# A change to a kernel

A Trainium2 kernel in raw Bass. Each change is traced through the code before it is run; then its result is given, and at the end why.

## The inputs

From the reference program:

~~~python
D_MODEL = 1024
BATCH = 1
SEQ = 256
DEPTH = 2
D_FF = 2816
CHUNK = 128
A_GROUPS = 4
A_GROUP_CH = 128
A_HALF = A_GROUPS * A_GROUP_CH
N_HEADS = 8
HEAD_DIM = 64
ATT_W = N_HEADS * HEAD_DIM
IDX_HEADS = 8
IDX_DIM = 64
TOPK_MAX = 256
Q_BLOCK = 128
ROPE_THETA = 10000.0
EPS = 1e-6
SPLIT_SIZES = (A_HALF, A_HALF, ATT_W, ATT_W, ATT_W, IDX_HEADS * IDX_DIM, IDX_DIM, IDX_HEADS, D_MODEL, D_MODEL)
SPLIT_POINTS = tuple(int(v) for v in np.cumsum(SPLIT_SIZES)[:-1])
N_IN = int(sum(SPLIT_SIZES))
N_HEADS_2 = 4
BRANCH_WIDTH = N_HEADS_2 * HEAD_DIM
N_BRANCHES = 4
RMS_EPS = 1e-6
DSW_PATTERNS = ((128, 1), (512, 4), (2048, 16))
MLA_Q_RANK = 192
MLA_KV_RANK = 128
MLA_NOPE_DIM = 64
MLA_ROPE_DIM = 32
MLA_V_DIM = 64
NSA_CMP_BLOCK = 32
NSA_CMP_STRIDE = 16
NSA_CMP_HIDDEN = 128
NSA_SEL_BLOCK = 64
NSA_TOP_N = 16
NSA_WINDOW = 512
NSA_KV_DIM = 64
NSA_FORCE_SCORE = 1e9
N_ALIBI_HEADS = 8
D_IN = sum(w for _, w in IN_SPLITS)
_drawn_inputs = setup_inputs
def setup_inputs(seed=0):
    out = dict(first_inputs(seed))
    for name, value in second_inputs(seed + 1).items():
        if name != "x":
            out[name + "_2"] = value
    return out
def setup_inputs(seed=0):
    import zlib
    import numpy as np
    out = dict(_drawn_inputs(seed))
    spreads = {}
    factors = {'b_gate': 7.769,
     'gmlp_ln_g': 4.687,
     'gmlp_ln_b': 8.0,
     'mla_q_norm_2': 8.0,
     'mla_kv_norm_2': 7.045,
     'nsa_pos_2': 4.08,
     'nsa_b1_2': 8.0,
     'nsa_b2_2': 8.0,
     'b_merge_2': 8.0}
    for name, (base, spread) in spreads.items():
        noise = np.random.default_rng([zlib.crc32(name.encode()), seed]).standard_normal(out[name].shape)
        drawn = base * np.exp(spread * noise) if base else spread * noise
        out[name] = __import__('jax').numpy.asarray(drawn.astype(out[name].dtype))
    for name, factor in factors.items():
        out[name] = (out[name] * factor).astype(out[name].dtype)
    return out
~~~

## The kernel

This version passes the check below. Parts that the changes do not touch are left out, as marked.

~~~python
from contextlib import ExitStack
import numpy as np
import concourse.bass as bass
from concourse import mybir
ALU = mybir.AluOpType
ACT = mybir.ActivationFunctionType
AX = mybir.AxisListType
F32 = mybir.dt.float32
F16 = mybir.dt.float16
BF16 = mybir.dt.bfloat16
P = 128
D = 1024
T = 256
TT = T // P
DEPTH = 2
DK = D // P
FF = 2816
FK = FF // P
EPS = 1e-6
NEG = -1e30
TAKEN = -3e38
PACK = 384
HD = 64
BW = 256
TOPK = 64
NCMP = 15
HALVES = ((0, P), (P, PACK))
# ... lines 28 to 38 stand in the diff
        if s in FFNS:
            for j in range(FK):
                out += [((s, "gate", j), DK, P, "split", (s, "gate", j)), ((s, "up", j), DK, P, "split", (s, "up", j))]
            out += [((s, "down", n), FK, P, "flow", (s, "down", n)) for n in range(DK)]
        elif s in MIX_A:
# ... lines 44 to 53 left out
        elif s in MIX_B:
# ... lines 55 to 77 left out
    for key, kt, width, kind, end in weight_pieces():
# ... lines 79 to 92 left out
PLACE, SIZE, SPLIT, LAST = lay_chunks()
# ... lines 94 to 102 left out
        elif s in MIX_A:
# ... lines 104 to 107 left out
        elif s in MIX_B:
# ... lines 109 to 133 left out
DVE_TAKES = {
    "A": ROPED_A,
    "B": [("cq", 0), ("ckv", 0), ("rk", 0), ("ag", 0), ("ag", 1), ("cmp", 0), ("cg", 0), ("cg", 1), ("bg", 0), ("bk", 0),
          ("bk", 1), ("bk", 2), ("bk", 3), ("bq", 0), ("bq", 1), ("bq", 2), ("bq", 3), ("bg", 1), ("dg", 0), ("dg", 1),
# ... lines 138 to 143 stand in the diff
        out[name] = (at, at + w)
        at += w
    return out, at
CONST, NCONST = sections([
# ... lines 148 to 154 stand in the diff
class Signal:
    def __init__(self, nc, ctx, name, keys):
        self.sem = ctx.enter_context(nc.semaphore(name))
        self.keys = list(keys)
# ... lines 159 to 161 left out
    def by(self, key):
        assert self.keys[self.n] == key, (self.sem.name, self.keys[self.n], key)
        self.n += 1
        return self.sem
    def at(self, key):
        return self.sem, self.count[key]
# ... lines 168 to 174 left out
def build(nc, x_in, w_in, par_in, gm_in, const_in, out):
    ctx = ExitStack()
    with ctx:
        def sb(name, shape, dtype=F32):
            return ctx.enter_context(nc.sbuf_tensor(name, shape, dtype))
        def signal(name, keys):
            return Signal(nc, ctx, name, keys)
        ring = sb("ring", [P, SLOTS, SLOT])
        w_high = ring[:, :, :].bitcast(BF16).rearrange("p s (n two) -> p s n two", two=2)[:, :, :, 1]
        w_low = sb("w_low", [P, SLOTS, SLOT], F16)
        xT = sb("xT", [P, DK, T])
        hP = sb("hP", [P, DK, 2, T], F16)
# ... lines 187 to 192 stand in the diff
        sq = sb("sq", [P, 2, T])
        acc = sb("acc", [P, T])
        diag = sb("diag", [P, T])
        rcol = sb("rcol", [P, 2, TT])
        WORK = 21380
        work = sb("work", [P, WORK])
        ps = ctx.enter_context(nc.psum_tensor("ps", [P, 8, 512], F32))
        def area(at, *shape):
            n = int(np.prod(shape))
            assert at + n <= WORK, (at, n)
            v = work[:, at:at + n]
            if len(shape) == 2:
                v = v.rearrange("p (a b) -> p a b", a=shape[0])
            if len(shape) == 3:
                v = v.rearrange("p (a b c) -> p a b c", a=shape[0], b=shape[1])
            return v, at + n
# ... lines 209 to 211 left out
        def const(name, h=None):
            a, b = CONST[name]
            v = con[:, a:b]
            return v if h is None else v.rearrange("p (h n) -> p h n", h=h)
        def param(name):
            a, b = PAR[name]
            return par[:, a:b]
# ... lines 219 to 221 left out
        hidden, e = pairs(0, FK)
# ... lines 223 to 245 left out
        stick_log, _ = area(shared, 4, PACK)
        a_qkT, e = area(e, 4, T)
        c_qkT, e = area(e, 4, T)
        zP, _ = pairs(e - 8 * T, DK)
# ... lines 250 to 275 left out
        e = max(e, after_z2)
# ... lines 277 to 282 stand in the diff
        con_landed = ctx.enter_context(nc.semaphore("con_landed"))
# ... lines 284 to 288 left out
        norms = STAGES
# ... lines 290 to 309 stand in the diff
        hid_high = signal("hid_high", [(s, j) for s in FFNS for j in range(FK)])
        hid_low = signal("hid_low", [(s, j) for s in FFNS for j in range(FK)])
        mixers = [s for s in STAGES if s in MIX_A + MIX_B]
# ... lines 313 to 380 left out
        with nc.Block() as block:
            @block.sync
            def _(sp):
# ... lines 384 to 393 left out
                for c in range(NCHUNK):
# ... lines 395 to 398 left out
                    if c == PLACE["F2", "gate", 8][0][0]:
                        sp.wait_ge(*done.at(("A0", "out", DK - 1)))
                        sp.dma_start(gm[:, :], gm_in[1]).then_inc(gm_landed, 16)
                    chunk(c)
                for n in range(DK):
                    sp.wait_ge(*last_out.at(n))
                    sp.dma_start(out[:, n, :], outs[:, n, :]).then_inc(written, 16)
                sp.wait_ge(written, 16 * DK)
            @block.gpsimd
            def _(pool):
# ... lines 409 to 418 left out
            def _(pe):
                seen = set()
                def weights(c, a, b):
                    for h in range(a // HALF, (b - 1) // HALF + 1):
                        if (c, h) not in seen:
                            seen.add((c, h))
                            pe.wait_ge(*split.at((c, h)))
# ... lines 426 to 442 stand in the diff
                def tile_tok(bank, key, piece, t, n):
                    for k in range(DK):
                        c, a = PLACE[piece][k]
                        weights(c, a, a + n)
                        slot, at_rest = c % SLOTS, (lambda part: hP[:, k, part, t * P:t * P + P])
                        nc.tensor.matmul(bank, at_rest(0), w_high[:, slot, a:a + n], start=(k == 0), stop=False)
                        nc.tensor.matmul(bank, at_rest(0), w_low[:, slot, a:a + n], start=False, stop=False)
                        mm = nc.tensor.matmul(bank, at_rest(1), w_high[:, slot, a:a + n], start=False, stop=(k == DK - 1))
# ... lines 451 to 482 stand in the diff
                        b = 2 * (j % 4)
                        if j >= 4:
                            pe.wait_ge(*silu_done.at((s, j - 4)))
                        tile(ps[:, b, 0:T], (s, "gate", j), DK, h_part)
# ... lines 487 to 506 stand in the diff
                            nc.tensor.matmul(ps[:, 4 + h + i, 0:P], q(h + i)[:, 0:P], k(h + i)[:, 0:P], start=True, stop=True)
                        for i in range(2):
                            mm = nc.tensor.matmul(ps[:, 4 + h + i, P:PACK], q(h + i)[:, P:T], k(h + i)[:, 0:T],
                                                  start=True, stop=True)
                    mm.then_inc(scores_ready.by((s, u)), 1)
                def turn(s, u):
                    pe.wait_ge(*probs_ready.at((s, u)))
                    for h in range(4):
                        for a in range(0, PACK, P):
                            mm = nc.tensor.transpose(ps[:, 4 + h, a:a + P], probs[:, h, a:a + P], const("ident"))
                    mm.then_inc(turned.by((s, u)), 1)
                def mix_values(v):
                    for h in range(4):
                        o = HD * (h % 2)
                        nc.tensor.matmul(ps[o:o + HD, 4 + h // 2, 0:T], v(0, h), probsT[:, h, 0:T], start=True, stop=False)
                        mm = nc.tensor.matmul(ps[o:o + HD, 4 + h // 2, P:T], v(1, h), probsT[:, h, T:PACK],
# ... lines 523 to 604 left out
                def mixer_b(s):
# ... lines 606 to 614 left out
                    def gemm(kind, n):
# ... lines 616 to 656 left out
                        elif kind == "hid":
                            pe.wait_ge(*blk_low.at(s))
                            for k in range(16):
                                ks = slice(k * NCMP, (k + 1) * NCMP)
                                mm = parts(ps[:, b, 0:NCMP], (s, "w1", n), k, 0, P, lambda part: blkP[:, n, part, ks], k == 0, k == 15)
                            mm.then_inc(done.by(end), 1)
                        elif kind == "kcmp":
                            pe.wait_ge(*taken(s, ("hid", 0)))
                            nc.tensor.matmul(ps[:, b, 0:NCMP], ring[:, whole(w2), 0:P], cmp_hid[:, 0, :],
                                             start=True, stop=True).then_inc(done.by(end), 1)
                        elif kind == "vcmp":
                            pe.wait_ge(*taken(s, ("hid", 1)))
                            nc.tensor.matmul(ps[0:NCMP, b, 0:HD], cmp_hid[:, 1, :], ring[:, whole(w2), P:P + HD],
                                             start=True, stop=True).then_inc(done.by(end), 1)
# ... lines 671 to 674 left out
                    def merge(br, n):
# ... lines 676 to 688 left out
                        elif br < 3:
                            pe.wait_ge(*merged.at((s, (p - 2) // DK, (p - 2) % DK)))
                        if n == 0:
# ... lines 692 to 699 stand in the diff
                    gemm("ag", 1)
# ... lines 701 to 734 left out
                    for h in range(4):
                        for t in range(TT):
                            a = (h // 2 * TT + t) * NCMP
                            mm = nc.tensor.matmul(ps[:, 4 + h % 2, a:a + NCMP], head(c_qkT, 0, h)[:, t * P:t * P + P],
# ... lines 739 to 742 left out
                    for h in range(4):
                        for t in range(TT):
                            a = (h * TT + t) * NCMP
                            mm = nc.tensor.transpose(ps[0:NCMP, 6 + h // 2, (h % 2 * TT + t) * P:(h % 2 * TT + t + 1) * P],
# ... lines 747 to 750 left out
                    for h in range(4):
                        o = HD * (h % 2)
                        mm = nc.tensor.matmul(ps[o:o + HD, 4 + h // 2, 0:T], v_cmp[0:NCMP, :], cmp_pT[0:NCMP, h, :],
                                              start=True, stop=True)
                    mm.then_inc(cmp_mixed.by(s), 1)
# ... lines 756 to 758 left out
                    for h in range(4):
                        q, k = head(d_qkT, 0, h), head(d_qkT, 2, h)
                        nc.tensor.matmul(ps[:, 4 + h, 0:T], k[:, 0:P], q, start=True, stop=True)
                        mm = nc.tensor.matmul(ps[:, 4 + h, T:PACK], k[:, P:T], q[:, P:T], start=True, stop=True)
                    mm.then_inc(stick_scores.by(s), 1)
# ... lines 764 to 766 left out
                    for h in range(4):
# ... lines 768 to 770 left out
                        mm = nc.tensor.matmul(ps[:, 4 + h, P:T], ones[:, :], sp_h[:, T:PACK], start=False, stop=True)
                    mm.then_inc(stick_sums.by(s), 1)
# ... lines 773 to 779 left out
                pe.wait_ge(*set_up.at("memory"))
# ... lines 781 to 787 stand in the diff
                        mixer_a(s)
                    elif s in MIX_B:
                        mixer_b(s)
# ... lines 791 to 819 stand in the diff
                        act.wait_ge(*done.at((s, "gate", j)))
# ... lines 821 to 824 left out
                        nc.scalar.activation(hidden[:, j, 0, :], ps[:, b + 1, 0:T], ACT.Copy).then_inc(hid_high.by((s, j)), 1)
                def exps(s, u):
                    act.wait_ge(*shifts_ready.at((s, u)))
                    for h in range(4):
                        for t, (a, b) in enumerate(HALVES):
                            ins = nc.scalar.activation(ps[:, 4 + h, a:b], ps[:, 4 + h, a:b], ACT.Exp,
                                                       bias=negmax[:, t, h:h + 1], accum_out=sums[:, t, h:h + 1])
                    ins.then_inc(exps_ready.by((s, u)), 1)
                def copy_turned(s, u):
                    act.wait_ge(*turned.at((s, u)))
                    nc.scalar.activation(probsT[:, :, :], ps[:, 4:8, 0:PACK], ACT.Copy).then_inc(turned_copied.by((s, u)), 1)
                def z_parts(s, n, z, bank):
                    act.wait_ge(*z_raw.at((s, n)))
                    nc.scalar.activation(z[:, n, 0, :], ps[:, bank, 0:T], ACT.Copy).then_inc(z_high.by((s, n)), 1)
                def mixer_a(s):
                    idx_scale = 64 ** -0.5 * 8 ** -0.5
                    def swap(kind, n):
                        b = BANK_A[kind, n]
                        act.wait_ge(*done.at((s, kind, n)))
# ... lines 844 to 912 left out
                def mixer_b(s):
# ... lines 914 to 1031 left out
                    nc.scalar.activation(cmp_pT[0:NCMP, :, :].rearrange("p (b h) t -> p b (h t)", b=2), ps[0:NCMP, 6:8, :],
                                         ACT.Copy).then_inc(cmp_copied.by(s), 1)
# ... lines 1034 to 1039 left out
                    nc.scalar.activation(ps[:, 4:8, 0:PACK], ps[:, 4:8, 0:PACK], ACT.Ln, bias=1.0).then_inc(stick_ln.by(s), 1)
# ... lines 1041 to 1051 left out
                            z_parts(s, n - 1, zP, 5 + 2 * ((n - 1) % 2))
# ... lines 1053 to 1059 stand in the diff
                        mixer_a(s)
                    elif s in MIX_B:
                        mixer_b(s)
# ... lines 1063 to 1109 stand in the diff
                        dve.wait_ge(*done.at((s, "up", j)))
                        dve.wait_ge(*silu_done.at((s, j)))
                        nc.vector.tensor_tensor(ps[:, b, 0:T], sig[:, j % 4, :], ps[:, b, 0:T], ALU.mult
                                                ).then_inc(hid_raw.by((s, j)), 1)
# ... lines 1114 to 1132 stand in the diff
                    nc.vector.tensor_tensor(ps[rows, bank, T:2 * T], ps[rows, bank, T:2 * T], sin, ALU.mult
# ... lines 1134 to 1253 left out
                def mixer_b(s):
# ... lines 1255 to 1289 left out
                    def y_parts(i):
                        u = "abcd"[i]
                        dve.wait_ge(*y_high.at((s, u)))
                        nc.vector.tensor_tensor(yP[:, 2 * i:2 * i + 2, 1, :], ps[:, 4:6, 0:T], yP[:, 2 * i:2 * i + 2, 0, :],
                                                ALU.subtract).then_inc(y_low.by((s, u)), 1)
# ... lines 1295 to 1298 left out
                    def merge(br, n):
                        p = DK * br + n
                        b = PAIR_B[p] + 1
                        dve.wait_ge(*done.at((s, "prod", br, n)))
# ... lines 1303 to 1315 left out
                    def z_parts(n):
                        b = 5 + 2 * (n % 2)
                        dve.wait_ge(*z_high.at((s, n)))
                        nc.vector.tensor_tensor(zP[:, n, 1, :], ps[:, b, 0:T], zP[:, n, 0, :], ALU.subtract
                                                ).then_inc(z_low.by((s, n)), 1)
                    def latent_low(j, kind, rows, latent):
# ... lines 1322 to 1327 stand in the diff
                    latent_low(1, "ckv", P, ckvP[:, 0, :, :])
# ... lines 1329 to 1337 left out
                    nc.vector.reciprocal(lat_r, lat_std).then_inc(lat_rooted.by(s), 1)
# ... lines 1339 to 1351 left out
                    nc.vector.tensor_tensor(blkP[:, :, 1, :], blk, blkP[:, :, 0, :], ALU.subtract).then_inc(blk_low.by(s), 1)
# ... lines 1353 to 1433 left out
                nc.vector.memset(ones[:, :], 1.0)
# ... lines 1435 to 1450 stand in the diff
                        mixer_a(s)
                    elif s in MIX_B:
# ... lines 1453 to 1494 left out
def vec(v):
    return v.reshape(-1, P).T
# ... lines 1497 to 1502 left out
        gu, down = a[name + "_w_gu"][l], a[name + "_w_down"][l]
# ... lines 1504 to 1507 left out
            out[s, "down", n] = tiles(down[:, P * n:P * n + P])
    s, w, at = MIX_A[l], a["w_in"][l], 0
    for kind, n, each in (("u", 4, P), ("va", 2, BW), ("q", 4, P), ("k", 4, P), ("v", 2, BW), ("qi", 4, P), ("ki", 1, HD),
                          ("wi", 1, 8), ("ga", DK, P), ("gb", DK, P)):
# ... lines 1512 to 1516 left out
    for kind, m in (("pa", a["w_pa"][l]), ("pb", a["w_pb"][l]), ("out", a["w_out"][l])):
# ... lines 1518 to 1524 left out
    w, at, cols = a["w_in_2"][l], 0, {}
# ... lines 1526 to 1528 left out
        cols[name] = w[:, at:at + n]
# ... lines 1530 to 1534 left out
    for kind in ("aq", "ak", "ag", "qc", "cg", "bg", "dq", "dk", "dg"):
# ... lines 1536 to 1562 left out
    for key, kt, width, _, _ in weight_pieces():
        m = pieces.pop(key)
        assert m.shape == (P, kt * width), (key, m.shape)
        for k, (c, at) in enumerate(PLACE[key]):
# ... lines 1567 to 1569 left out
def lay_out_params(a):
    gains = {"F0": a["ffn1_norm"][0], "A0": a["mix_norm"][0], "F1": a["ffn2_norm"][0], "F2": a["ffn1_norm"][1],
# ... lines 1572 to 1578 stand in the diff
    par = np.concatenate(cols, axis=1)
    assert par.shape[1] == NPAR
# ... lines 1581 to 1598 left out
~~~

## The check

Each version is built for the chip and then run in the instruction-level simulator with its race detector on. The run must end, and the outputs must be finite and agree with the reference within bounds. A version can fail by a data race, a semaphore race, a deadlock, NaN or inf, wrong values, a read of memory that it has not written, or a refusal by the build. The simulator fills memory that was never written with NaN and refuses most reads of bytes that still belong to an earlier tile.

## Change 1, to the kernel above

~~~diff
--- before.py
+++ after.py
@@ -28,11 +28,16 @@
 SLOTS = 6
 SLOT = 2048
 HALF = 1024
-STAGES = ("F0", "A0", "F1", "F2", "A1", "F3", "N1", "B0", "B1", "N2")
+STAGES = ("F0", "A0", "F1", "F2", "A1", "F3", "B0", "B1", "N2")
 PREV = dict(zip(STAGES, (None,) + STAGES[:-1]))
 FFNS = ("F0", "F1", "F2", "F3")
 MIX_A = ("A0", "A1")
 MIX_B = ("B0", "B1")
+HEAD = {s: DK if s == "F0" else 6 if PREV[s] in FFNS else 4 for s in STAGES}
+STREAMS = {s: 2 if s == "B0" else 1 for s in STAGES}
+RAW_BANK = (5, 7)
+ROOT_BANK = (6, 4)
+LATE_BANK = {4: 1, 5: 2, 6: 3, 7: 4}
 def weight_pieces():
     out = []
     for s in STAGES:
@@ -138,6 +143,14 @@
           ("vcmp", 0)]}
 UNITS_B = ("a", "s", "w", "b")
 UNITS_A = (0, 1)
+def half_keys(s):
+    return ([(s, n, 2) for n in range(HEAD[s])] + [(s, n, t) for t in range(TT) for n in range(HEAD[s], DK)])
+def half_of(s, n, t):
+    return (s, n, 2 if n < HEAD[s] else t)
+def span(t):
+    return slice(0, T) if t == 2 else slice(t * P, t * P + P)
+def after(s):
+    return STAGES[STAGES.index(s) + 1]
 def sections(widths):
     at, out = 0, {}
     for name, w in widths:
@@ -148,7 +161,7 @@
     ("ident", P), ("cos64", T), ("sin64", T), ("cos32", T), ("sin32", T),
     ("causal", PACK), ("alibi_a", 4 * PACK), ("alibi_c", 4 * PACK), ("alibi_cmp", 4 * TT * NCMP),
     ("upto", P), ("before", PACK), ("later", P)])
-PAR, NPAR = sections([("g_" + s, DK) for s in STAGES]
+PAR, NPAR = sections([("g_" + s, DK) for s in STAGES + ("N1",)]
                      + [("b_gate", DEPTH * 2 * DK), ("b_merge", DEPTH * 4 * DK), ("g_q", DEPTH * 2), ("g_kv", DEPTH),
                         ("b1", DEPTH * 2), ("b2_k", DEPTH), ("pos", DEPTH * 32), ("b2_v", DEPTH * HD)])
 GM, NGM = sections([("ln_g", 512), ("ln_b", 512), ("b_s", 512), ("w_s", 512)])
@@ -187,6 +200,9 @@
         con = sb("con", [P, NCONST])
         par = sb("par", [P, NPAR])
         gm = sb("gm", [P, NGM])
+        both_gains = sb("both_gains", [P, DK])
+        small_eps = sb("small_eps", [P, TT])
+        rcol_n = sb("rcol_n", [P, 2, TT])
         half_bias = sb("half_bias", [P, DEPTH * 6 * DK])
         ones = sb("ones", [P, P])
         eps = sb("eps", [P, 2])
@@ -277,6 +293,8 @@
         rope_b2, _ = area(e, 4, T)
         cmp_pT, e = area(e, 4, T)
         outs, _ = area(0, DK, T)
+        sq_n, e = area(16384, 2, T)
+        acc_n, _ = area(e, T)
         x_landed = [ctx.enter_context(nc.semaphore(f"x_landed{i}")) for i in range(4)]
         par_landed = ctx.enter_context(nc.semaphore("par_landed"))
         ident_landed = ctx.enter_context(nc.semaphore("ident_landed"))
@@ -290,20 +308,28 @@
         split = signal("split", [(c, h) for c in range(NCHUNK) if SPLIT[c] for h in range(2) if SIZE[c] > HALF * h])
         done = signal("done", tile_order())
         chunk_done = signal("chunk_done", [c for c in range(NCHUNK) if LAST[c][1]])
-        x_done = signal("x_done", [(s, n) for s in STAGES[:-1] for n in range(DK)])
+        x_done = signal("x_done", [k for s in STAGES[1:] for k in half_keys(s)])
+        half_done = signal("half_done", [(s, n) for s in STAGES[:-1] for n in range(HEAD[after(s)], DK)])
         set_up = signal("set_up", ["memory"])
         halved = signal("halved", ["bias"])
-        squared = signal("squared", [(s, n) for s in norms for n in range(DK)])
-        summed = signal("summed", [(s, n) for s in norms for n in range(1, DK - 1)])
-        stat_done = signal("stat_done", norms)
-        rooted = signal("rooted", norms)
-        inverted = signal("inverted", norms)
-        diag_made = signal("diag_made", [(s, t) for s in norms for t in range(TT)])
-        spread = signal("spread", norms)
-        inner = [s for s in norms if s not in ("N1", "N2")]
-        normed = signal("normed", [(s, k) for s in inner for k in range(DK)])
-        high = signal("high", [(s, k) for s in inner for k in range(DK)])
-        low = signal("low", [(s, k) for s in inner for k in range(DK)])
+        squared = signal("squared", [k + (i,) for s in norms for k in half_keys(s) for i in range(STREAMS[s])])
+        summed = signal("summed", [k + (i,) for s in norms for k in half_keys(s) if 0 < k[1] < DK - 1 for i in range(STREAMS[s])])
+        by_half = [(s, t) for s in norms for t in range(TT)]
+        stat_done = signal("stat_done", by_half)
+        offset = signal("offset", [("B0", t) for t in range(TT)])
+        rooted = signal("rooted", by_half)
+        inverted = signal("inverted", by_half)
+        diag_made = signal("diag_made", by_half)
+        spread = signal("spread", by_half)
+        rooted_n = signal("rooted_n", ["N1"])
+        inverted_n = signal("inverted_n", ["N1"])
+        diag_n = signal("diag_n", ["N1"])
+        spread_n = signal("spread_n", ["N1"])
+        x_normed = signal("x_normed", range(DK))
+        inner = [s for s in norms if s != "N2"]
+        normed = signal("normed", [(s, k, t) for s in inner for t in range(TT) for k in range(DK)])
+        high = signal("high", [(s, k, t) for s in inner for t in range(TT) for k in range(DK)])
+        low = signal("low", [(s, k, t) for s in inner for t in range(TT) for k in range(DK)])
         last_out = signal("last_out", range(DK))
         silu_done = signal("silu_done", [(s, j) for s in FFNS for j in range(FK)])
         hid_raw = signal("hid_raw", [(s, j) for s in FFNS for j in range(FK)])
@@ -426,17 +452,18 @@
                 def whole(c):
                     pe.wait_ge(*chunk_landed(c))
                     return c % SLOTS
-                def step(bank, key, k, kt, rhs, m=P):
+                def step(bank, key, k, kt, rhs, m=P, ends=True):
                     c, a = PLACE[key][k]
                     weights(c, a, a + m)
                     slot = c % SLOTS
                     nc.tensor.matmul(bank, w_high[:, slot, a:a + m], rhs(k, 0), start=(k == 0), stop=False)
                     nc.tensor.matmul(bank, w_high[:, slot, a:a + m], rhs(k, 1), start=False, stop=False)
                     mm = nc.tensor.matmul(bank, w_low[:, slot, a:a + m], rhs(k, 0), start=False, stop=(k == kt - 1))
-                    if k == kt - 1:
+                    if ends and k == kt - 1:
                         mm.then_inc(done.by(key), 1)
-                    elif PLACE[key][k + 1][0] != c:
+                    elif ends and PLACE[key][k + 1][0] != c:
                         mm.then_inc(chunk_done.by(c), 1)
+                    return mm
                 def tile(bank, key, kt, rhs, m=P):
                     for k in range(kt):
                         step(bank, key, k, kt, rhs, m)
@@ -451,32 +478,45 @@
                     mm.then_inc(done.by(key), 1)
                 def h_part(k, part):
                     return hP[:, k, part, :]
+                def norm_sums(s, t):
+                    b = ROOT_BANK[t]
+                    for i in range(STREAMS[s]):
+                        pe.wait_ge(*summed.at(half_of(s, DK - 2, t) + (i,)))
+                        pe.wait_ge(*squared.at(half_of(s, DK - 1, t) + (i,)))
+                        a, q = (acc, sq) if i == 0 else (acc_n, sq_n)
+                        nc.tensor.matmul(ps[:, b, T + i:T + i + 1], a[:, span(t)], ones[:, 0:1], start=True, stop=False)
+                        mm = nc.tensor.matmul(ps[:, b, T + i:T + i + 1], q[:, 1, span(t)], ones[:, 0:1], start=False, stop=True)
+                    mm.then_inc(stat_done.by((s, t)), 1)
+                def norm_spread(s, t):
+                    pe.wait_ge(*diag_made.at((s, t)))
+                    nc.tensor.matmul(ps[:, ROOT_BANK[t], 0:P], ones[:, :], diag[:, span(t)], start=True, stop=True
+                                     ).then_inc(spread.by((s, t)), 1)
                 def first_tiles(s, keys):
-                    for k in range(DK):
-                        pe.wait_ge(*low.at((s, k)))
-                        for b, key in enumerate(keys):
-                            step(ps[:, b, 0:T], key, k, DK, h_part)
-                def idle_work(n):
-                    for _ in range(n):
-                        nc.tensor.matmul(ps[:, 3, 0:T], ones[:, 0:HD].bitcast(BF16), ones[:, :].bitcast(BF16), start=True, stop=True)
-                def norm(s):
-                    if s == "B0":
-                        idle_work(40)
-                    pe.wait_ge(*summed.at((s, DK - 2)))
                     for t in range(TT):
-                        nc.tensor.matmul(ps[:, 1 + t, 0:1], acc[:, t * P:t * P + P], ones[:, 0:1], start=True, stop=False)
-                    idle_work(5)
-                    pe.wait_ge(*squared.at((s, DK - 1)))
-                    for t in range(TT):
-                        mm = nc.tensor.matmul(ps[:, 1 + t, 0:1], sq[:, 1, t * P:t * P + P], ones[:, 0:1], start=False, stop=True)
-                    mm.then_inc(stat_done.by(s), 1)
-                    idle_work(8)
-                    for t in range(TT):
-                        pe.wait_ge(*diag_made.at((s, t)))
-                        mm = nc.tensor.matmul(ps[:, 7, t * P:t * P + P], ones[:, :], diag[:, t * P:t * P + P], start=True, stop=True)
-                    mm.then_inc(spread.by(s), 1)
-                    if s in inner:
-                        idle_work(14)
+                        for k in range(DK):
+                            pe.wait_ge(*low.at((s, k, t)))
+                            for b, key in enumerate(keys):
+                                step(ps[:, b, span(t)], key, k, DK, lambda k, part: hP[:, k, part, span(t)], ends=(t == 1))
+                            if s != "F0" and t == 0 and k == 1:
+                                norm_sums(s, 1)
+                            if s != "F0" and t == 0 and k == 4:
+                                norm_spread(s, 1)
+                def last_tiles(s, kind, kt, rhs, sums_at, spread_at):
+                    nxt = after(s)
+                    for n in range(HEAD[nxt], DK):
+                        for k in range(kt):
+                            mm = step(ps[:, n, 0:P], (s, kind, n), k, kt, lambda k, part: rhs(k, part)[:, 0:P], ends=False)
+                        mm.then_inc(half_done.by((s, n)), 1)
+                    i = 0
+                    for n in range(HEAD[nxt], DK):
+                        pe.wait_ge(*x_done.at(half_of(nxt, LATE_BANK[n], 0)))
+                        for k in range(kt):
+                            step(ps[:, LATE_BANK[n], 0:P], (s, kind, n), k, kt, lambda k, part: rhs(k, part)[:, P:T])
+                            i += 1
+                            if i == sums_at:
+                                norm_sums(nxt, 0)
+                            if i == spread_at:
+                                norm_spread(nxt, 0)
                 def ffn(s):
                     first_tiles(s, [(s, "gate", 0), (s, "up", 0), (s, "gate", 1), (s, "up", 1)])
                     for j in range(2, FK):
@@ -487,20 +527,20 @@
                         if j >= 4:
                             pe.wait_ge(*hid_low.at((s, j - 4)))
                         tile(ps[:, b + 1, 0:T], (s, "up", j), DK, h_part)
-                    for n in range(DK):
+                    for n in range(HEAD[after(s)]):
                         if n < 4:
                             pe.wait_ge(*hid_low.at((s, FK - 2 + n // 2)))
                         for k in range(FK):
                             if n == 0:
                                 pe.wait_ge(*hid_low.at((s, k)))
                             step(ps[:, n, 0:T], (s, "down", n), k, FK, lambda k, part: hidden[:, k, part, :])
+                    last_tiles(s, "down", FK, lambda k, part: hidden[:, k, part, :], 8, 20)
                 def product_out(s, z):
                     for k in range(DK):
                         pe.wait_ge(*z_low.at((s, k)))
                         for n in range(4):
                             step(ps[:, n, 0:T], (s, "out", n), k, DK, lambda k, part: z[:, k, part, :])
-                    for n in range(4, DK):
-                        tile(ps[:, n, 0:T], (s, "out", n), DK, lambda k, part: z[:, k, part, :])
+                    last_tiles(s, "out", DK, lambda k, part: z[:, k, part, :], 7, 18)
                 def scores(s, u, q, k):
                     for h in range(0, 4, 2):
                         for i in range(2):
@@ -692,8 +732,13 @@
                             pe.wait_ge(*y_low.at((s, "abcd"[br])))
                         tile(ps[:, b + 1, 0:T], (s, "prod", br, n), 2, lambda k, part: yP[:, 2 * br + k, part, :])
                     first_tiles(s, [(s, "aq", 0), (s, "aq", 1), (s, "ak", 0), (s, "ak", 1)])
+                    if s == "B0":
+                        pe.wait_ge(*diag_n.at("N1"))
+                        nc.tensor.matmul(ps[:, 5, 0:T], ones[:, :], diag[:, :], start=True, stop=True).then_inc(spread_n.by("N1"), 1)
                     gemm("cq", 0), gemm("ckv", 0), gemm("rk", 0), gemm("av", 0), gemm("lat", 0), gemm("av", 1)
                     pe.wait_ge(*taken(s, ("ak", 1)))
+                    if s == "B0":
+                        pe.wait_ge(*x_normed.at(DK - 1))
                     scores(s, "a", lambda h: head(a_qkT, 0, h), lambda h: head(a_qkT, 2, h))
                     gemm("qc", 0), gemm("qc", 1), gemm("kc", 0), gemm("cvg", 0), gemm("cvg", 1), gemm("rkv", 0), gemm("ag", 0)
                     turn(s, "a")
@@ -781,7 +826,11 @@
                 for s in STAGES:
                     if s == "A0":
                         pe.wait_ge(con_landed, 16)
-                    norm(s)
+                    if s in ("F0", "N2"):
+                        for t in range(TT) if s == "F0" else (1,):
+                            norm_sums(s, t)
+                        for t in range(TT) if s == "F0" else (1,):
+                            norm_spread(s, t)
                     if s in FFNS:
                         ffn(s)
                     elif s in MIX_A:
@@ -791,29 +840,91 @@
             @block.scalar
             def _(act):
                 own = Chain(nc, ctx, act, "act_chain")
+                def square(s, n, t):
+                    if s == "F0":
+                        act.wait_ge(x_landed[n // 2], 16)
+                    else:
+                        act.wait_ge(*x_done.at((s, n, t)))
+                    for i in range(STREAMS[s]):
+                        if n >= 3:
+                            act.wait_ge(*summed.at(half_of(s, n - 2, t) + (i,)))
+                        if i == 0:
+                            ins = nc.scalar.activation(sq[:, n % 2, span(t)] if n else ps[:, 0, 0:T], xT[:, n, span(t)], ACT.Square)
+                        else:
+                            ins = nc.scalar.activation(sq_n[:, n % 2, span(t)] if n else ps[:, 0, T:2 * T], xT[:, n, span(t)],
+                                                       ACT.Square, scale=param("g_N1")[:, n:n + 1])
+                        ins.then_inc(squared.by((s, n, t, i)), 1)
+                def root(s, t):
+                    act.wait_ge(*stat_done.at((s, t)))
+                    sums_x = ps[:, ROOT_BANK[t], T:T + 1]
+                    if s == "B0":
+                        ins = nc.scalar.activation(rcol_n[:, 0, t:t + 1], sums_x, ACT.Sqrt, scale=1.0 / D, bias=eps[:, 0:1])
+                        if t == 1:
+                            ins.then_inc(rooted_n.by("N1"), 1)
+                        act.wait_ge(*offset.at((s, t)))
+                        nc.scalar.activation(rcol[:, 0, t:t + 1], ps[:, ROOT_BANK[t], T + 1:T + 2], ACT.Sqrt, scale=1.0 / D,
+                                             bias=small_eps[:, t:t + 1]).then_inc(rooted.by((s, t)), 1)
+                    else:
+                        nc.scalar.activation(rcol[:, 0, t:t + 1], sums_x, ACT.Sqrt, scale=1.0 / D, bias=eps[:, 0:1]
+                                             ).then_inc(rooted.by((s, t)), 1)
+                def diagonal(s, t):
+                    act.wait_ge(*inverted.at((s, t)))
+                    nc.scalar.activation(diag[:, span(t)], const("ident"), ACT.Copy, scale=rcol[:, 1, t:t + 1]
+                                         ).then_inc(diag_made.by((s, t)), 1)
+                def high_part(s, k, t):
+                    act.wait_ge(*normed.at((s, k, t)))
+                    nc.scalar.activation(hP[:, k, 0, span(t)], ps[:, RAW_BANK[k % 2], 0:P], ACT.Copy
+                                         ).then_inc(high.by((s, k, t)), 1)
+                def first_norm(s):
+                    for n in range(DK):
+                        square(s, n, 2)
+                    root(s, 0), root(s, 1)
+                    act.wait_ge(ident_landed, 16)
+                    diagonal(s, 0), diagonal(s, 1)
+                    for t in range(TT):
+                        for k in range(DK):
+                            high_part(s, k, t)
                 def norm(s):
                     nc.scalar.preload_act_table(ACT.Sqrt)
-                    for n in range(DK):
-                        if s == "F0":
-                            act.wait_ge(x_landed[n // 2], 16)
-                        else:
-                            act.wait_ge(*x_done.at((PREV[s], n)))
-                        if n >= 3:
-                            act.wait_ge(*summed.at((s, n - 2)))
-                        nc.scalar.activation(sq[:, n % 2, :] if n else ps[:, 0, 0:T], xT[:, n, :], ACT.Square
-                                             ).then_inc(squared.by((s, n)), 1)
-                    act.wait_ge(*stat_done.at(s))
-                    nc.scalar.activation(rcol[:, 0, :].rearrange("p (t o) -> p t o", o=1), ps[:, 1:3, 0:1], ACT.Sqrt,
-                                         scale=1.0 / D, bias=eps[:, 0:1]).then_inc(rooted.by(s), 1)
-                    if s == "F0":
-                        act.wait_ge(ident_landed, 16)
-                    act.wait_ge(*inverted.at(s))
-                    for t in range(TT):
-                        nc.scalar.activation(diag[:, t * P:t * P + P], const("ident"), ACT.Copy, scale=rcol[:, 1, t:t + 1]
-                                             ).then_inc(diag_made.by((s, t)), 1)
-                    for k in range(DK if s in inner else 0):
-                        act.wait_ge(*normed.at((s, k)))
-                        nc.scalar.activation(hP[:, k, 0, :], ps[:, 4 + k % 3, 0:T], ACT.Copy).then_inc(high.by((s, k)), 1)
+                    for n in range(HEAD[s]):
+                        square(s, n, 2)
+                    for n in range(HEAD[s], DK):
+                        square(s, n, 0)
+                    root(s, 0)
+                    if HEAD[s] == 4:
+                        square(s, 4, 1)
+                        diagonal(s, 0)
+                        square(s, 5, 1)
+                        if s == "N2":
+                            square(s, 6, 1), square(s, 7, 1)
+                            root(s, 1), diagonal(s, 1)
+                            return
+                        high_part(s, 0, 0)
+                        square(s, 6, 1)
+                        high_part(s, 1, 0), high_part(s, 2, 0)
+                        square(s, 7, 1)
+                        high_part(s, 3, 0)
+                        root(s, 1)
+                        high_part(s, 4, 0), high_part(s, 5, 0)
+                        diagonal(s, 1)
+                        high_part(s, 6, 0), high_part(s, 7, 0)
+                    else:
+                        diagonal(s, 0)
+                        high_part(s, 0, 0)
+                        square(s, 6, 1)
+                        for k in range(1, 6):
+                            high_part(s, k, 0)
+                        square(s, 7, 1)
+                        high_part(s, 6, 0), high_part(s, 7, 0)
+                        root(s, 1)
+                        diagonal(s, 1)
+                    for k in range(DK):
+                        high_part(s, k, 1)
+                    if s == "B0":
+                        act.wait_ge(*inverted_n.at("N1"))
+                        for t in range(TT):
+                            ins = nc.scalar.activation(diag[:, span(t)], const("ident"), ACT.Copy, scale=rcol_n[:, 1, t:t + 1])
+                        ins.then_inc(diag_n.by("N1"), 1)
                 def ffn(s):
                     for j in range(FK):
                         b = 2 * (j % 4)
@@ -1053,7 +1164,10 @@
                     z_parts(s, DK - 1, zP, 7)
                 act.wait_ge(*set_up.at("memory"))
                 for s in STAGES:
-                    norm(s)
+                    if s == "F0":
+                        first_norm(s)
+                    else:
+                        norm(s)
                     if s in FFNS:
                         ffn(s)
                     elif s in MIX_A:
@@ -1063,47 +1177,63 @@
             @block.vector
             def _(dve):
                 chain = Chain(nc, ctx, dve, "dve_chain")
-                def add_square(s, n):
-                    dve.wait_ge(*squared.at((s, n)))
-                    if n == 1:
-                        dve.wait_ge(*squared.at((s, 0)))
+                def add_square(s, n, t):
+                    for i in range(STREAMS[s]):
+                        dve.wait_ge(*squared.at((s, n, t, i)))
+                        if n == 1:
+                            dve.wait_ge(*squared.at((s, 0, 2, i)))
+                        else:
+                            dve.wait_ge(*summed.at(half_of(s, n - 1, t) + (i,)))
+                        a, q = (acc, sq) if i == 0 else (acc_n, sq_n)
+                        so_far = ps[:, 0, i * T + span(t).start:i * T + span(t).stop]
+                        nc.vector.tensor_tensor(a[:, span(t)] if n == DK - 2 else so_far, q[:, n % 2, span(t)], so_far, ALU.add
+                                                ).then_inc(summed.by((s, n, t, i)), 1)
+                def invert(s, t):
+                    if s == "B0":
+                        dve.wait_ge(*stat_done.at((s, t)))
+                        nc.vector.tensor_scalar(small_eps[:, t:t + 1], ps[:, ROOT_BANK[t], T:T + 1], EPS / D, EPS * EPS,
+                                                ALU.mult, ALU.add).then_inc(offset.by((s, t)), 1)
+                    dve.wait_ge(*rooted.at((s, t)))
+                    nc.vector.reciprocal(rcol[:, 1, t:t + 1], rcol[:, 0, t:t + 1]).then_inc(inverted.by((s, t)), 1)
+                def scaled(s, k, t):
+                    dve.wait_ge(*spread.at((s, t)))
+                    g = (both_gains if s == "B0" else param("g_" + s))[:, k:k + 1]
+                    x, r = xT[:, k, span(t)], ps[:, ROOT_BANK[t], 0:P]
+                    if s == "N2":
+                        ins = nc.vector.scalar_tensor_tensor(outs[:, k, span(t)], x, g, r, ALU.mult, ALU.mult)
+                        if t == 1:
+                            ins.then_inc(last_out.by(k), 1)
+                        return
+                    if k >= 2:
+                        dve.wait_ge(*low.at((s, k - 2, t)))
+                    elif t == 1:
+                        dve.wait_ge(*low.at((s, k + 6, 0)))
+                    nc.vector.scalar_tensor_tensor(ps[:, RAW_BANK[k % 2], 0:P], x, g, r, ALU.mult, ALU.mult
+                                                   ).then_inc(normed.by((s, k, t)), 1)
+                def low_part(s, k, t):
+                    if s == "N2":
+                        return
+                    dve.wait_ge(*high.at((s, k, t)))
+                    nc.vector.tensor_tensor(hP[:, k, 1, span(t)], ps[:, RAW_BANK[k % 2], 0:P], hP[:, k, 0, span(t)], ALU.subtract
+                                            ).then_inc(low.by((s, k, t)), 1)
+                def row_tiles(s, t):
+                    scaled(s, 0, t)
+                    for k in range(1, DK):
+                        scaled(s, k, t)
+                        low_part(s, k - 1, t)
+                    low_part(s, DK - 1, t)
+                def first_norm(s):
+                    invert(s, 0), invert(s, 1)
+                    row_tiles(s, 0), row_tiles(s, 1)
+                def update(s, kind, n, t, scale):
+                    if t == 0:
+                        dve.wait_ge(*half_done.at((s, n)))
                     else:
-                        dve.wait_ge(*summed.at((s, n - 1)))
-                    nc.vector.tensor_tensor(acc[:, :] if n == DK - 2 else ps[:, 0, 0:T], sq[:, n % 2, :], ps[:, 0, 0:T], ALU.add
-                                            ).then_inc(summed.by((s, n)), 1)
-                def norm(s):
-                    dve.wait_ge(*rooted.at(s))
-                    nc.vector.reciprocal(rcol[:, 1, :], rcol[:, 0, :]).then_inc(inverted.by(s), 1)
-                    dve.wait_ge(*spread.at(s))
-                    def scaled(k, dst):
-                        return nc.vector.scalar_tensor_tensor(dst, xT[:, k, :], param("g_" + s)[:, k:k + 1], ps[:, 7, 0:T],
-                                                              ALU.mult, ALU.mult)
-                    def low_part(k):
-                        dve.wait_ge(*high.at((s, k)))
-                        nc.vector.tensor_tensor(hP[:, k, 1, :], ps[:, 4 + k % 3, 0:T], hP[:, k, 0, :], ALU.subtract
-                                                ).then_inc(low.by((s, k)), 1)
-                    if s == "N1":
-                        for k in range(DK):
-                            scaled(k, xT[:, k, :]).then_inc(x_done.by((s, k)), 1)
-                            if k >= 2:
-                                add_square("B0", k - 1)
-                    elif s == "N2":
-                        for k in range(DK):
-                            scaled(k, outs[:, k, :]).then_inc(last_out.by(k), 1)
-                    else:
-                        for k in range(DK):
-                            if k >= 3:
-                                dve.wait_ge(*low.at((s, k - 3)))
-                            scaled(k, ps[:, 4 + k % 3, 0:T]).then_inc(normed.by((s, k)), 1)
-                            if k:
-                                low_part(k - 1)
-                        low_part(DK - 1)
-                def update(s, kind, n, scale):
-                    dve.wait_ge(*done.at((s, kind, n)))
-                    nc.vector.scalar_tensor_tensor(xT[:, n, :], ps[:, n, 0:T], scale, xT[:, n, :], ALU.mult, ALU.add
-                                                   ).then_inc(x_done.by((s, n)), 1)
-                def after(s):
-                    return STAGES[STAGES.index(s) + 1]
+                        dve.wait_ge(*done.at((s, kind, n)))
+                    b = LATE_BANK[n] if t == 1 else n
+                    y = ps[:, b, 0:T] if t == 2 else ps[:, b, 0:P]
+                    nc.vector.scalar_tensor_tensor(xT[:, n, span(t)], y, scale, xT[:, n, span(t)], ALU.mult, ALU.add
+                                                   ).then_inc(x_done.by((after(s), n, t)), 1)
                 def ffn(s):
                     for j in range(FK):
                         b = 2 * (j % 4) + 1
@@ -1114,19 +1244,59 @@
                         dve.wait_ge(*hid_high.at((s, j)))
                         nc.vector.tensor_tensor(hidden[:, j, 1, :], ps[:, b, 0:T], hidden[:, j, 0, :], ALU.subtract
                                                 ).then_inc(hid_low.by((s, j)), 1)
-                    for n in range(DK):
-                        update(s, "down", n, 0.5)
-                        if 1 <= n <= DK - 2:
-                            add_square(after(s), n)
+                    nxt = after(s)
+                    for n in range(6):
+                        update(s, "down", n, 2, 0.5)
+                        if n:
+                            add_square(nxt, n, 2)
+                    update(s, "down", 6, 0, 0.5)
+                    add_square(nxt, 6, 0)
+                    update(s, "down", 7, 0, 0.5)
+                    invert(nxt, 0)
+                    scaled(nxt, 0, 0)
+                    update(s, "down", 6, 1, 0.5)
+                    add_square(nxt, 6, 1)
+                    for k in range(1, 6):
+                        scaled(nxt, k, 0)
+                        low_part(nxt, k - 1, 0)
+                    update(s, "down", 7, 1, 0.5)
+                    scaled(nxt, 6, 0)
+                    low_part(nxt, 5, 0)
+                    scaled(nxt, 7, 0)
+                    low_part(nxt, 6, 0), low_part(nxt, 7, 0)
+                    invert(nxt, 1)
+                    row_tiles(nxt, 1)
                 def updates_out(s, scale):
+                    nxt = after(s)
                     for n in range(4):
-                        update(s, "out", n, scale)
-                    for n in range(4, DK):
-                        if n == 4:
-                            add_square(after(s), 1), add_square(after(s), 2), add_square(after(s), 3)
-                        update(s, "out", n, scale)
-                        if n <= DK - 2:
-                            add_square(after(s), n)
+                        update(s, "out", n, 2, scale)
+                    for n in range(1, 4):
+                        add_square(nxt, n, 2)
+                    for n in range(4, 7):
+                        update(s, "out", n, 0, scale)
+                        add_square(nxt, n, 0)
+                    update(s, "out", 7, 0, scale)
+                    update(s, "out", 4, 1, scale)
+                    add_square(nxt, 4, 1)
+                    invert(nxt, 0)
+                    update(s, "out", 5, 1, scale)
+                    add_square(nxt, 5, 1)
+                    scaled(nxt, 0, 0)
+                    update(s, "out", 6, 1, scale)
+                    add_square(nxt, 6, 1)
+                    for k in range(1, 3):
+                        scaled(nxt, k, 0)
+                        low_part(nxt, k - 1, 0)
+                    update(s, "out", 7, 1, scale)
+                    for k in range(3, 6):
+                        scaled(nxt, k, 0)
+                        low_part(nxt, k - 1, 0)
+                    invert(nxt, 1)
+                    for k in range(6, DK):
+                        scaled(nxt, k, 0)
+                        low_part(nxt, k - 1, 0)
+                    low_part(nxt, DK - 1, 0)
+                    row_tiles(nxt, 1)
                 def rotate(s, t, rows, bank, cos, sin, product):
                     dve.wait_ge(*swapped.at((s,) + t))
                     nc.vector.tensor_tensor(product, ps[rows, bank, 0:T], cos, ALU.mult).then_inc(cos_done.by((s,) + t), 1)
@@ -1322,6 +1492,13 @@
                         nc.vector.scalar_tensor_tensor(latent[0:rows, 1, :], ps[0:rows, BANK_B[kind, 0], 0:T], latent_gain(l, j, rows),
                                                        latent[0:rows, 0, :], ALU.mult, ALU.subtract
                                                        ).then_inc(taken_dve.by((s, kind, 0)) if j < 2 else rk_low.by(s), 1)
+                    if s == "B0":
+                        dve.wait_ge(*rooted_n.at("N1"))
+                        nc.vector.reciprocal(rcol_n[:, 1, :], rcol_n[:, 0, :]).then_inc(inverted_n.by("N1"), 1)
+                        dve.wait_ge(*spread_n.at("N1"))
+                        for k in range(DK):
+                            nc.vector.scalar_tensor_tensor(xT[:, k, :], xT[:, k, :], param("g_N1")[:, k:k + 1], ps[:, 5, 0:T],
+                                                           ALU.mult, ALU.mult).then_inc(x_normed.by(k), 1)
                     dve.wait_ge(*lat_high.at((s, 0)))
                     latent_low(0, "cq", P, cqP[:, 0, :, :])
                     dve.wait_ge(*lat_high.at((s, 1)))
@@ -1435,16 +1612,18 @@
                 nc.vector.memset(eps[:, 0:1], EPS)
                 nc.vector.memset(eps[:, 1:2], 96 * EPS).then_inc(set_up.by("memory"), 1)
                 for n in range(1, DK - 1):
-                    add_square("F0", n)
+                    add_square("F0", n, 2)
                 dve.wait_ge(par_landed, 16)
+                nc.vector.tensor_tensor(both_gains[:, :], param("g_N1"), param("g_B0"), ALU.mult)
                 a = PAR["b_gate"][0]
                 nc.vector.tensor_scalar(half_bias[:, :], par[:, a:a + DEPTH * 6 * DK], 0.5, None, ALU.mult
                                         ).then_inc(halved.by("bias"), 1)
                 dve.wait_ge(ident_landed, 16)
                 for s in STAGES:
+                    if s == "F0":
+                        first_norm(s)
                     if s == "A0":
                         dve.wait_ge(con_landed, 16)
-                    norm(s)
                     if s in FFNS:
                         ffn(s)
                     elif s in MIX_A:
@@ -1572,7 +1751,7 @@
              "A1": a["mix_norm"][1], "F3": a["ffn2_norm"][1], "N1": a["final_norm"], "B0": a["norm_g_2"][0],
              "B1": a["norm_g_2"][1], "N2": a["final_norm_g_2"]}
     pad = np.zeros((DEPTH, 64), np.float32)
-    cols = [vec(gains[s]) for s in STAGES]
+    cols = [vec(gains[s]) for s in STAGES + ("N1",)]
     cols += [vec(a["b_gate"]), vec(a["b_merge_2"]), vec(np.concatenate([a["mla_q_norm_2"], pad], axis=1)),
              vec(a["mla_kv_norm_2"]), vec(a["nsa_b1_2"]), vec(np.tile(a["nsa_b2_2"][:, 0], (1, 2))),
              a["nsa_pos_2"].transpose(1, 3, 0, 2).reshape(P, -1), rows(a["nsa_b2_2"][:, 1])]
~~~

### Trace

1. Hunks in order.
 - STAGES loses "N1"; HEAD becomes F0 8, A0/F2/A1/B0 6, F1/F3/B1/N2 4; STREAMS is 2 for B0. RAW_BANK, ROOT_BANK and LATE_BANK are added.
 - `half_keys`, `half_of`, `span` and `after` are added; PAR and `cols` keep g_N1, now last.
 - New SBUF: `both_gains`, `small_eps`, `rcol_n`; `sq_n`/`acc_n` at work offset 16384.
 - Norm signals are rekeyed by token half; `half_done`, `offset`, `rooted_n`, `inverted_n`, `diag_n`, `spread_n`, `x_normed` are added.
 - PE: `step(ends=)`, `norm_sums`, `norm_spread`, halved `first_tiles`, `last_tiles`, N1 spread in bank 5 inside `mixer_b`.
 - ACT: squares, roots, diagonals and high parts by half.
 - DVE: sums, inverts, scaling and updates by half; N1 applied to xT inside `mixer_b`; `both_gains` computed.

2. Space and placement: `sq_n` is 512 words, 16384 to 16896, and `acc_n` ends at 17152, below WORK = 21380. `hidden` holds 22·2·256 F16 values, 5632 words from 0, so the F3 down tiles do not meet them. The small tensors add under 100 bytes per partition.

3. Arithmetic of the fused norm. With S1 = sum x² and S2 = sum (x·g)², N1 followed by B0 gives x·g1·g2/sqrt(S2/D + EPS·(S1/D + EPS)). `small_eps` is S1·EPS/D + EPS·EPS, and the root adds it to S2/D. The algebra agrees; `both_gains` is g_N1·g_B0. It is written after `par_landed`, and many later DVE waits lie before its B0 read.

4. Squares and sums. Does `square(6, 1)` overwrite `sq[0, P:T]` early? It waits `summed.at(half_of(s, 4, 1))`, which for HEAD 6 is (4,2) and for HEAD 4 is (4,1); either covers the previous reader. `square(7, 1)` waits on index 5 likewise. In B0, ACT issues (0,0),(0,1),(1,0) in turn, so DVE's wait on squared(1,2,0) follows both bank-0 writes. Emission order matches `half_keys`: ffn (6,0),(7,0),(6,1),(7,1); out 4..7 at t=0, then 4..7 at t=1.

5. Late tiles. For ffn, n=6 goes to bank 3 after x_done(3,2), n=7 to bank 4 after x_done(4,2). For out tiles, n=4..7 go to banks 1,2,3,4; bank 4 waits x_done(4,0), since its first half sat there. `norm_sums(nxt, 0)` starts a group in bank 6 only after summed(6,0), so `update(6, 0)` has read bank 6. The first halves are complete before another `start=True` clears written bits in their bank. These close.

6. Ring capacity. Two down pieces hold 5632 columns, at most four 2048-column chunks; four out pieces hold 4096, at most three. SLOTS is 6, so retaining them through both passes does not need an early release. `ends=False` withholds the release until the second pass.

7. Deadlock, ffn: sums at step 8 need only the `half_done` tiles, spread at step 20 needs `diagonal(s, 0)`. The second half of tile 6 finishes at step 22. ACT does diagonal 0, high 0, square(6,1), high 1..5, square(7,1); DVE does scaled 0, update(6,1), scaled to 5 and low to 4, update(7,1), then scaled 6 and 7 and low 5 to 7. No reversed pair appears.

8. Deadlock, out tiles: the ends are at steps 8,16,24,32. DVE's `invert(nxt, 0)` follows add_square(4,1), and ACT squares (4,1) before `diagonal(s, 0)`; both need only step 8, while PE waits for the diagonal at 18. ACT's `root(s, 1)` before high(4) needs PE sums after low(1), already available. `norm_spread(s,1)` at k=4 waits for a diagonal that follows high(5); low(4) and high(5) do not need that spread. N2 takes its own PE calls after the mixer. This closes too.

9. Next stage's first tiles use banks 0..3 for the keys printed. low(0,0) comes after update(6,1), bank 3, and add_square(6,1), bank 0, in both DVE sequences. The t=1 start in a bank clears bits of a completed t=0 group only. Raw values alternate banks 5 and 7, with low(k-2) guarding reuse; ACT reads one while DVE writes the other.

10. N1's deferred write of xT: PE puts the spread in bank 5 after low(7,1), and `diag_n` follows ACT's high parts. DVE scales xT, and PE waits `x_normed.at(DK - 1)` before scores in banks 4..7. Whether the cq to av gemms use bank 5 is decided by BANK_B, which is left out; no verdict rests on it.

11. Now the B0 root bank. PE finishes the two sums with `mm.then_inc(stat_done.by((s, t)), 1)`. ACT's `root` does `act.wait_ge(*stat_done.at((s, t)))`, then Sqrt reads `ps[:, ROOT_BANK[t], T:T + 1]`. DVE's `invert` does `dve.wait_ge(*stat_done.at((s, t)))`, then `tensor_scalar` reads that same column into `small_eps`. For t=0 both touch bank 6, all four quadrants; for t=1 bank 4. Is one made to wait for the other?

12. `offset` orders only ACT's second Sqrt, on column T+1, behind DVE. ACT's first Sqrt precedes that wait, and DVE waits for `rooted` only after its own read. The first two reads are therefore released together by one PE increment. In t=0 DVE has finished `update(7, 0)` and ACT has squared (7,0) before either wait is satisfied, so both engines may already stand there.

13. The data is only read, so bytes alone show no hazard. The Trainium skill's PSUM page, however, states that two engines in one bank and quadrant at once collide, reads against reads included, with an error and possibly wrong data. The non-B0 path has no such pair: DVE touches only rcol after `rooted`. It is not printed whether the detector counts read pairs, so that part stays open.

14. Weighing: the sums, banks, ring and wait chains close on the printed lines. The one fault found is the unordered ACT and DVE read of bank 6 (then bank 4) at B0, an access pair released by the same semaphore. The unseen gemm banks are a lesser risk. The forecast is a PSUM bank conflict, with a real chance of passing if read pairs are not reported.

Verdict before the run: it fails with a data race (chance of passing: 45 in 100).

### Result

The version failed with a data race.

~~~text
PsumBankConflict: PSUM bank conflict (core 0): Activation READ(ps) and the earlier DVE READ(ps) both use PSUM bank 6, partitions 0-31, and nothing orders them: the earlier instruction is DVE instruction #823 and engine Activation is only synchronized with DVE instructions through #822.
Prior Instruction I-22193 : DVE TensorScalarPtr wait:S[stat_done]>=13 out=[dt.float32@small_eps_set:[[2, 128], [1, 1]]] in=[dt.float32@ps_set+3328:[[4096, 128], [1, 1]], 0.0000000009765625, 0.000000000001] op0=AluOpType.mult reverse0=False op1=AluOpType.add reverse1=False apply_transpose=False is_tensor_scalar_addr=False is_scalar_tensor_tensor=False is_tensor_tensor_scan=False negate_second_output=False  update:S[offset]++1
Current Instruction I-19571 : ACT Activation wait:S[stat_done]>=13 out=[dt.float32@rcol_n_set:[[4, 128], [1, 1]]] in=[dt.float32@ps_set+3328:[[4096, 128], [1, 1]], dt.float32@eps_set:[[2, 128], [1, 1]], 0.0009765625, 0] func=ActivationFunctionType.Sqrt 
~~~

## Trying a fix

Steps 11 to 13 found this fault. I-22193 is DVE's `small_eps` read (#823) and I-19571 is ACT's `rcol_n` Sqrt; `stat_done>=13` is B0, t=0, bank 6. Moving the `offset` wait before both Sqrts orders t=0 and bank 4's t=1 alike.

~~~diff
--- before.py
+++ after.py
@@ -859,8 +859,8 @@
                     sums_x = ps[:, ROOT_BANK[t], T:T + 1]
                     if s == "B0":
+                        act.wait_ge(*offset.at((s, t)))
                         ins = nc.scalar.activation(rcol_n[:, 0, t:t + 1], sums_x, ACT.Sqrt, scale=1.0 / D, bias=eps[:, 0:1])
                         if t == 1:
                             ins.then_inc(rooted_n.by("N1"), 1)
-                        act.wait_ge(*offset.at((s, t)))
                         nc.scalar.activation(rcol[:, 0, t:t + 1], ps[:, ROOT_BANK[t], T + 1:T + 2], ACT.Sqrt, scale=1.0 / D,
                                              bias=small_eps[:, t:t + 1]).then_inc(rooted.by((s, t)), 1)
~~~

DVE increments `offset` after its read and waits for `rooted` before going on, so ACT's two Sqrts lie between. ACT already needed `offset` before the second Sqrt, and DVE needs only `stat_done` to give it, so no new cycle arises. Counts and space stay unchanged. The remaining risk is the part of B0 that the run had not reached: the N1 spread in bank 5, whose gemm neighbours rest on left-out lines. A pass is more likely than not. Chance of passing: 71 in 100.

The patched version passed the check.

The run confirms the cure: with `offset` waited for first, DVE's read ends before either Sqrt starts, at both halves, and no later fault was reported, bank 5 included. The patched version was not run on a chip. It gives up only the overlap of that read with the first Sqrt, which was the collision. The order could also be set in `invert`, behind a new signal from the first Sqrt.

## Why change 1 failed

The rule that decides the case is that of the Trainium skill's PSUM page, which the check also applies: two engines may not use one bank and quadrant at once, reads against reads included. By that page a run on the chip would be harmed whenever the reads overlap: an error status and possibly wrong data.

Before the change, DVE's `norm` waited on `rooted` and took the root from `rcol`, so ACT alone read the finished sums in PSUM, in banks 1 and 2.

The trace in hindsight. The forecast was right, and for the reported cause. Steps 11 and 12 decided it, and both hold.

Step 13 left open whether the detector counts read pairs; the failing run settles that it does. The 45 rested on that doubt.

Step 10's bank question rested on BANK_B, which is left out. The failing run does not settle it; the patched version ran through that part with no conflict reported. Steps 2 and 6 also lean on `pairs` and `lay_chunks`, whose bodies are left out.

To carry over. When a change lets a second engine read a PSUM value straight after the producer's semaphore, check every pair of accesses by two engines in that bank and quadrant, reads included, and find the wait that puts one after the other. A wait that an engine makes after its own read does not put that read behind the other engine's.
